# A change to a kernel

A Trainium2 kernel in raw Bass. Each change is traced through the code before it is run; then its result is given, and at the end why.

## The inputs

From the reference program:

~~~python
D_MODEL = 1024
BATCH = 1
SEQ = 128
DEPTH = 1
DEC_BATCH = 1
DEC_SEQ = 2048
PAST_LEN = 128
GRID_W = 64
D_HYENA = 512
D_RET = 512
N_RET_HEADS = 4
RET_HEAD_DIM = D_RET // N_RET_HEADS
RET_CHUNK = 128
SHORT_CONV = 3
FILTER_EMB = 33
FILTER_HIDDEN = 64
N_EXPERTS = 16
EC_CAPACITY_FACTOR = 2
D_EXPERT = 1024
ROPE_BASE = 10000.0
EPS = 1e-6
IN_COLS = 3 * D_HYENA + 4 * D_RET + 2 * D_MODEL
kernel_name = "hybrid_hyena_retention_ec_dit_step"
F32 = jnp.float32
~~~

The reference program's inputs, by name, type and shape:

~~~text
x_prompt: float32 [1, 128, 1024]
x_sample: float32 [1, 2048, 1024]
state_ret_fwd: float32 [1, 1, 4, 128, 128]
state_ret_bwd: float32 [1, 1, 4, 128, 128]
c: float32 [1, 1024]
c_ctx: float32 [1024]
w_mod: float32 [1, 1024, 6144]
b_mod: float32 [1, 6144]
norm1_g: float32 [1, 1024]
w_in: float32 [1, 1024, 5632]
hy_conv_w: float32 [1, 3, 1536]
hy_conv_b: float32 [1, 1536]
hy_f_w1: float32 [1, 33, 64]
hy_f_b1: float32 [1, 64]
hy_f_freq: float32 [1, 64]
hy_f_w2: float32 [1, 64, 64]
hy_f_b2: float32 [1, 64]
hy_f_w3: float32 [1, 64, 1024]
hy_decay: float32 [1, 1024]
hy_bias: float32 [1, 512]
ret_decay_fwd: float32 [1, 4]
ret_decay_bwd: float32 [1, 4]
ret_gn_g: float32 [1, 512]
w_hy_o: float32 [1, 512, 1024]
w_ret_o: float32 [1, 512, 1024]
w_out: float32 [1, 1024, 1024]
norm2_g: float32 [1, 1024]
w_router: float32 [1, 1024, 16]
w_e_gate: float32 [1, 16, 1024, 1024]
w_e_up: float32 [1, 16, 1024, 1024]
w_e_down: float32 [1, 16, 1024, 1024]
norm_f_g: float32 [1024]
~~~

## The kernel

This version passes the check below. Parts that the changes do not touch are left out, as marked.

~~~python
import numpy as np
import concourse.bass as bass
from concourse import mybir
from contextlib import ExitStack
F32 = mybir.dt.float32
I32 = mybir.dt.int32
BF16 = mybir.dt.bfloat16
F32R = mybir.dt.float32r
ALU = mybir.AluOpType
ACT = mybir.ActivationFunctionType
AX = mybir.AxisListType
P = 128
DM = 1024
KT = DM // P
LAT, CTX = 2048, 128
NLAT = LAT // P
# ... lines 17 to 21 left out
NE, CAP, CCAP = 16, 2 * LAT // 16, 2 * CTX // 16
# ... lines 23 to 26 left out
GRID_W = 64
class Steps:
    def __init__(self, sem, steps):
        self.sem = sem
# ... lines 31 to 34 left out
    def at(self, rnd, step):
        return (rnd + 2) * self.k + self.steps.index(step) + 1
    def inc(self, step):
        assert self.steps[self.next % self.k] == step, (self.steps[self.next % self.k], step)
        self.next += 1
        return self.sem, 1
# ... lines 41 to 54 left out
def makers(nc, ctx, s, phase):
    sb = lambda n, sh, dt=F32: ctx.enter_context(nc.sbuf_tensor(f"{phase}_{n}", sh, dt))
    pb = lambda n, sh: ctx.enter_context(nc.psum_tensor(f"{phase}_{n}", sh, F32))
    def sem(n):
        s["own"].append(s["stack"].enter_context(nc.semaphore(f"{phase}_{n}")))
        return s["own"][-1]
# ... lines 61 to 64 left out
        for sem in each if isinstance(each, list) else [each]:
            sp.sem_inc(sem, HAD)
def retire(sp, s):
    for sem in s["last"]:
# ... lines 69 to 71 left out
def constants():
    f8 = np.float64
    c = {}
    c["ident"] = np.eye(P)
    def position_features(pos, L):
        t = pos / (L - 1)
        ang = (2 * np.pi * pos / L)[:, None] * np.linspace(1e-4, 15, 16)[None, :]
        return np.concatenate([t[:, None], np.cos(ang), -np.sin(ang)], axis=1).T, t
    n2, j = np.meshgrid(np.arange(N2), np.arange(K1), indexing="ij")
    ahead, behind = (32 * j + n2).ravel().astype(f8), (LAT - 32 * j - n2).ravel().astype(f8)
    zf, tf = position_features(ahead, LAT)
    zb, tb = position_features(behind, LAT)
    cf, ctf = position_features(np.arange(CTX, dtype=f8), CTX)
    cb, ctb = position_features(CTX - np.arange(CTX, dtype=f8), CTX)
# ... lines 86 to 91 left out
    n1, k1 = np.arange(P)[:, None], np.arange(K1)[None, :]
    ph = -2 * np.pi * n1 * (k1 + 0.5) / P
    f1 = np.stack([np.cos(ph), np.sin(ph)], axis=2).reshape(P, P)
    f1[64:] *= -1.0
    c["f1"] = f1
    up = np.zeros((P, 2, P))
    up[:64, 0], up[64:, 1] = f1[:64], f1[:64]
    c["f1u"] = up.reshape(P, 2 * P)
    n2, k2 = np.arange(N2), np.arange(N2)
    tg = np.zeros((PAIRS, P, 384))
    for p in range(PAIRS):
        for b in range(2):
            kk = 2 * p + b
            ph = -2 * np.pi * (n2[:, None] * (kk + 0.5) / 4096 + n2[:, None] * k2[None, :] / N2)
# ... lines 106 to 115 left out
    n1, k1 = np.arange(K1)[None, :], np.arange(K1)[:, None]
    ph = 2 * np.pi * n1 * (k1 + 0.5) / P
    c["f2"] = (np.stack([np.cos(ph), -np.sin(ph)], axis=1) * (2.0 / 4096)).reshape(P, K1)
    n, k = np.arange(256)[:, None], np.arange(P)[None, :]
    ph = -2 * np.pi * n * (k + 0.5) / 256
    cc = np.concatenate([np.cos(ph), np.sin(ph)], 1)
    cc[128:] *= -1.0
    c["cf"] = np.concatenate([cc[:128], cc[128:]], 1)
    ph = 2 * np.pi * np.arange(P)[None, :] * (np.arange(P)[:, None] + 0.5) / 256
    c["ci"] = np.concatenate([np.cos(ph), -np.sin(ph)], 1) * (2.0 / 256)
    inv = 10000.0 ** (-np.arange(32) / 32.0)
    pos = np.arange(LAT)
    ar, ac = (pos // GRID_W)[:, None] * inv, (pos % GRID_W)[:, None] * inv
    cos = np.concatenate([np.cos(ar), np.cos(ar), np.cos(ac), np.cos(ac)], 1)
    sin = np.concatenate([-np.sin(ar), np.sin(ar), -np.sin(ac), np.sin(ac)], 1)
    cos = np.concatenate([cos, np.ones((CTX, P))])
    sin = np.concatenate([sin, np.zeros((CTX, P))])
    c["rope"] = np.concatenate([cos, sin, cos * HD ** -0.5, sin * HD ** -0.5], 1).reshape(NT, P, 512)
    j, i = np.arange(P)[:, None], np.arange(P)[None, :]
    c["dist"] = np.concatenate([np.maximum(i - j, 0), np.maximum(j - i, 0),
                                np.broadcast_to(i + 1, (P, P)), np.broadcast_to(P - i, (P, P))], 1)
    c["expo"] = np.concatenate([P - 1 - j, j], 1)
    q = np.arange(P)
# ... lines 139 to 144 stand in the diff
TWO_PI_A, TWO_PI_B = 6.28125, 1.93500518798828125e-3
TWO_PI_C = 2 * np.pi - TWO_PI_A - TWO_PI_B
ROUND = 1.5 * 2.0 ** 23
def phase_filters(nc, d, s):
    CH, WB = 12, 3
    CHUNKS = [(512 * b, min(512, TOK - 512 * b)) for b in range(5)]
    with ExitStack() as ctx:
        sb, pb, sem, counted = makers(nc, ctx, s, "filters")
        wm = sb("wm", [P, WB, KT, 512])
        cond = sb("cond", [P, KT, 2])
# ... lines 155 to 158 left out
        parts = sb("parts", [P, 2, 512])
# ... lines 160 to 169 left out
        f1 = sb("f1", [P, P])
# ... lines 171 to 189 left out
        PM, VM = counted("pe_mod", ["parts"]), counted("dve_mod", ["parts"])
# ... lines 191 to 199 left out
        with nc.Block() as block:
            @block.sync
            def _(sp):
# ... lines 203 to 206 left out
                for h, (r1, r2) in enumerate(((0, 0), (33, 64))):
# ... lines 208 to 213 left out
                for dst, src in ((w3, "f_w3"), (negt, "negt"), (f1, "f1"), (cf, "cf"), (bias0, "hy_bias")):
                    sp.dma_start(dst[:], d[src]).then_inc(ld, 16)
# ... lines 216 to 221 left out
                sp.dma_start(s["ident"][:], d["ident"]).then_inc(lc, 16)
                def chunk(t):
                    if t >= WB:
                        sp.wait_ge(PM.sem, PM.at(t - WB, "parts"))
# ... lines 226 to 244 left out
            def _(pe):
                for steps in (PL, PM, PR, PT, PS):
                    steps.give(pe)
                def layer(n, w, src):
# ... lines 249 to 252 left out
                    pe.matmul(pa[:, b, 0:m], w[:], src[:, at:at + m], start=True, stop=True).then_inc(*PL.inc("z"))
                def mod_parts(t):
                    pe.wait_ge(wld[t % WB], 16 * (t // WB + 1))
                    pe.wait_ge(VM.sem, VM.at(t - 2, "parts"))
# ... lines 257 to 260 left out
                    mm.then_inc(*PM.inc("parts"))
                def mod_row(t):
                    pe.wait_ge(VM.sem, VM.at(t, "parts"))
                    pe.wait_ge(VR.sem, VR.at(t - 1, "row"))
                    pe.matmul(pmt[0:2, :], sel[:], parts[:, t % 2, :], start=True, stop=True).then_inc(*PR.inc("row"))
# ... lines 266 to 314 left out
            def _(act):
# ... lines 316 to 329 left out
                def sine(n):
# ... lines 331 to 336 left out
                    for h in range(2):
                        rows = slice(64 * h, 64 * h + 64)
                        if b < 4:
                            to = hid2[rows, 8 * b:8 * b + 8, 64 * h:64 * h + 64]
# ... lines 341 to 371 left out
            def _(v):
# ... lines 373 to 379 left out
                v.tensor_tensor(fb[:], fcol[:, 0:3:2], fcol[:, 1:2].broadcast_to([P, 2]), ALU.mult).then_inc(bar, 1)
                def reduced(n):
# ... lines 382 to 384 left out
                    v.tensor_scalar(r, a, float(1 / (2 * np.pi)), ROUND, ALU.mult, ALU.add).then_inc(*VL.inc("r"))
                    v.wait_ge(VL.sem, VL.at(n, "r"))
                    v.tensor_scalar(r, r, -ROUND, None, ALU.add).then_inc(*VL.inc("q"))
                    v.wait_ge(VL.sem, VL.at(n, "q"))
                    v.scalar_tensor_tensor(a, r, -TWO_PI_A, a, ALU.mult, ALU.add).then_inc(*VL.inc("a"))
                    v.wait_ge(VL.sem, VL.at(n, "a"))
                    v.scalar_tensor_tensor(a, r, -TWO_PI_B, a, ALU.mult, ALU.add).then_inc(*VL.inc("b"))
                    v.wait_ge(VL.sem, VL.at(n, "b"))
                    v.scalar_tensor_tensor(r, r, -TWO_PI_C, a, ALU.mult, ALU.add).then_inc(*VL.inc("c"))
                    v.wait_ge(VL.sem, VL.at(n, "c"))
                    v.tensor_scalar(a, r, 3.1415925, -3.1415925, ALU.min, ALU.max).then_inc(*VL.inc("m"))
                def mod_parts(t):
                    v.wait_ge(PM.sem, PM.at(t, "parts"))
                    v.wait_ge(PR.sem, PR.at(t - 2, "row"))
                    v.tensor_copy(parts[:, t % 2, :], pm[:, t % 2, :]).then_inc(*VM.inc("parts"))
                def mod_row(t):
                    v.wait_ge(PR.sem, PR.at(t, "row"))
                    cut = slice(512 * t, 512 * t + 512)
                    v.tensor_tensor(mrow[:, cut], pmt[0:2, :], bmod[:, cut], ALU.add).then_inc(*VR.inc("row"))
                def taps_of(t):
# ... lines 405 to 414 left out
                    v.tensor_tensor(taps[0:1, t % 2, :], taps[0:1, t % 2, :], bias0[:], ALU.add).then_inc(*VT.inc("taps"))
# ... lines 416 to 482 left out
    sb = lambda n, sh, dt=F32: ctx.enter_context(nc.sbuf_tensor(n, sh, dt))
    return {
        "own": [], "last": [], "stack": ExitStack(), "last_stack": ExitStack(),
        "ident": sb("ident", [P, P]),
        "scale1": sb("scale1", [P, KT, 2]),
        "shift1": sb("shift1", [P, KT, 2]),
        "aff": sb("aff", [P, NT, NE]),
    }
def log_decays_vector(v, lg, raw, tmp, done_a, done_v):
# ... lines 492 to 494 left out
    v.tensor_scalar(w, y, 1.0, None, ALU.add).then_inc(done_v, 1)
    v.wait_ge(done_a, 2)
    v.tensor_scalar(a, w, -1.0, 1e-30, ALU.add, ALU.max).then_inc(done_v, 1)
# ... lines 498 to 503 left out
    v.tensor_tensor(e, e, a, ALU.add).then_inc(done_v, 1)
# ... lines 505 to 514 left out
def phase_tokens(nc, d, s):
    with ExitStack() as ctx:
        sb, pb, sem, counted = makers(nc, ctx, s, "tokens")
# ... lines 518 to 548 left out
        ldw, ldc = [sem(f"ld_w{n}") for n in range(3)], sem("ld_c")
# ... lines 550 to 571 left out
        with nc.Block() as block:
            @block.sync
            def _(sp):
                had(sp, hst, qst, vst, kst, sst)
                sp.dma_start(raw[:], d["ret_decay"].partition_broadcast(P)).then_inc(ldc, 16)
                sp.dma_start(expo[:], d["expo"]).then_inc(ldc, 16)
                sp.dma_start(gn[:], d["ret_gn_g"].partition_broadcast(P)).then_inc(ldc, 16)
                sp.dma_start(state[:, 0, :], d["state_f"]).then_inc(ldc, 16)
# ... lines 580 to 622 left out
                sp.wait_ge(ldc, 64)
# ... lines 624 to 628 left out
                for h in range(2):
# ... lines 630 to 633 left out
                    sp.wait_ge(sst[h], 16 * (NLAT // 2) + HAD)
# ... lines 635 to 691 left out
            def _(act):
# ... lines 693 to 699 left out
                act.activation(dec[:], lg[:], ACT.Exp, scale=float(P)).then_inc(cs, 1)
# ... lines 701 to 752 left out
            def _(v):
# ... lines 754 to 756 left out
                v.wait_ge(ldc, 64)
                log_decays_vector(v, lg, raw, tmp, ca, cv)
                v.wait_ge(cs, 4)
                def front(t, h, cond, k):
# ... lines 761 to 763 left out
                    for m in range(KT // 2, KT):
                        v.tensor_scalar(hT[:, m, :], tp[:, P * m:P * m + P], s["scale1"][:, m, cond:cond + 1],
                                        s["shift1"][:, m, cond:cond + 1], ALU.mult, ALU.add).then_inc(*VF.inc(f"h{m}"))
# ... lines 767 to 775 left out
                def turn(t, h, k, n, name):
# ... lines 777 to 792 left out
                    v.tensor_tensor(qk[:, n, :], cosm[:], sinm[:], ALU.add).then_inc(*VB.inc(name))
# ... lines 794 to 796 left out
                def back_2(t, h, k):
# ... lines 798 to 801 left out
                    for e in range(HEADS):
# ... lines 803 to 805 left out
                        else:
                            v.wait_ge(VB.sem, VB.at(t - 1, f"s{e}"))
                            v.scalar_tensor_tensor(state[:, 1 - h, cut], state[:, h, cut], dec[:, e:e + 1],
                                                   pq[2][:, cut], ALU.mult, ALU.add).then_inc(*VB.inc(f"s{e}"))
# ... lines 810 to 829 left out
            def _(g):
                GB.give(g)
                g.wait_ge(cs, 4)
                g.wait_ge(ldc, 64)
# ... lines 834 to 851 left out
def phase_hyena_in(nc, d, s):
    GR = N2 // 4
    with ExitStack() as ctx:
        sb, pb, sem, counted = makers(nc, ctx, s, "hyin")
# ... lines 856 to 864 left out
        f1 = sb("f1u", [P, 2 * P])
# ... lines 866 to 883 left out
        ldc = sem("ld_hyc")
# ... lines 885 to 893 left out
        with nc.Block() as block:
            @block.sync
            def _(sp):
                had(sp, xst, cst, ust)
                sp.dma_start(conv[:], d["conv"].rearrange("i p z k -> p i z k")).then_inc(ldc, 16)
                sp.dma_start(f1[:], d["f1u"]).then_inc(ldc, 16)
# ... lines 900 to 926 left out
            def _(pe):
                PS.give(pe)
                pe.wait_ge(ldc, 32)
                def block_of(i, h, k):
# ... lines 931 to 967 left out
                    pe.transpose(pt[:, 0, 0:P], u[:, LAT:TOK], s["ident"][:]).then_inc(*PS.inc("TC"))
# ... lines 969 to 973 left out
            def _(act):
                AS.give(act)
                AW.give(act)
                act.wait_ge(ldc, 32)
# ... lines 978 to 1009 left out
                for m in range(len(PIECES)):
                    act.wait_ge(hld[m % 4], 16 * (m // 4 + 1))
                    src, at = piece(m)
                    act.activation(at(hh), src, ACT.Copy).then_inc(h_act, 1)
# ... lines 1014 to 1018 left out
            def _(v):
                VS.give(v)
                VW.give(v)
                v.wait_ge(ldc, 32)
# ... lines 1023 to 1028 left out
                def block_of(i):
                    def convolve(m):
                        v.wait_ge(AS.sem, AS.at(i, f"c{m}"))
                        for step, (tap, off) in (("a", (0, 0)), ("b", (2, 2))):
                            if step == "b":
                                v.wait_ge(VS.sem, VS.at(i, f"a{m}"))
                            v.scalar_tensor_tensor(c[:, m % 2, 1:ZW - 1], z[:, off:off + ZW - 2],
                                                   conv[:, take(i, 1), m, tap], c[:, m % 2, 1:ZW - 1],
                                                   ALU.mult, ALU.add).then_inc(*VS.inc(f"{step}{m}"))
# ... lines 1038 to 1060 left out
                for m in range(len(PIECES)):
                    v.wait_ge(h_act, m + 1)
                    src, at = piece(m)
                    v.tensor_tensor(at(hl), src, at(hh).bitcast(F32), ALU.subtract).then_inc(h_dve, 1)
# ... lines 1065 to 1070 left out
def phase_spectrum(nc, d, s):
    SL = 4
    LOOP = PAIRS - SL
    with ExitStack() as ctx:
        sb, pb, sem, counted = makers(nc, ctx, s, "spectrum")
# ... lines 1076 to 1102 left out
        with nc.Block() as block:
# ... lines 1104 to 1126 left out
            def _(pe):
# ... lines 1128 to 1142 left out
                def back(t, m):
                    pe.wait_ge(VS.sem, VS.at(t, "a1"))
# ... lines 1145 to 1188 left out
def phase_hyena_out(nc, d, s):
    with ExitStack() as ctx:
        sb, pb, sem, counted = makers(nc, ctx, s, "hyout")
# ... lines 1192 to 1200 left out
        pr = sb("pr", [P, 4, 512])
        yc = sb("yc", [P, CB, P])
        py = pb("py", [P, 4, 512])
        pc = pb("pc", [P, 3, 512])
        ldc, stc = sem("ld_c4"), sem("st_c4")
# ... lines 1206 to 1210 left out
        with nc.Block() as block:
            @block.sync
            def _(sp):
                had(sp, st)
                for dst, src in ((uc[:], d["uctx"]), (kc[:], d["cspec"].rearrange("a p c -> p a c")), (cf[:], d["cf"]),
                                 (ci[:], d["ci"]), (f2[:], d["f2"]),
                                 (xc[:], d["x2"][:, :, LAT + 2:LAT + 2 + CTX].rearrange("i p c -> p i c"))):
                    sp.dma_start(dst, src).then_inc(ldc, 16)
# ... lines 1219 to 1237 left out
            def _(pe):
                PS.give(pe)
                pe.wait_ge(ldc, 96)
# ... lines 1241 to 1259 left out
            def _(v):
                VS.give(v)
                v.wait_ge(cpe, 1)
                v.wait_ge(ldc, 96)
                for n, (r, k) in enumerate(((0, 0), (1, 1), (0, 1), (1, 0))):
                    v.tensor_tensor(pr[:, n, :], pc[:, r, :], kc[:, k, :], ALU.mult).then_inc(cdv, 1)
                v.wait_ge(cdv, 4)
                v.tensor_tensor(pr[:, 0, :], pr[:, 0, :], pr[:, 1, :], ALU.subtract).then_inc(cdv, 1)
                v.wait_ge(cdv, 5)
                v.tensor_tensor(pr[:, 1, :], pr[:, 2, :], pr[:, 3, :], ALU.add).then_inc(cdv, 1)
# ... lines 1270 to 1282 left out
def phase_retention(nc, d, s):
    SL = 4
    LOOP = 12
    with ExitStack() as ctx:
        sb, pb, sem, counted = makers(nc, ctx, s, "retention")
# ... lines 1288 to 1313 left out
        ldc = sem("ld_c5")
# ... lines 1315 to 1336 left out
        with nc.Block() as block:
            @block.sync
            def _(sp):
                had(sp, st)
                sp.dma_start(raw[:], d["ret_decay"].partition_broadcast(P)).then_inc(ldc, 16)
                sp.dma_start(dist[:].rearrange("p a b -> p (a b)"), d["dist"]).then_inc(ldc, 16)
                sp.dma_start(back_state[:, 0, :], d["state_b"]).then_inc(ldc, 16)
                def load(r, m, k):
                    t = chunk(r)
                    context = isinstance(r, int) and r == NLAT
                    if not (isinstance(r, int) and r < SL):
                        sp.wait_ge(PO.sem, PO.at(r - SL, "o"))
                        sp.wait_ge(VB.sem, VB.at(r - SL, "y"))
                        sp.wait_ge(GB.sem, GB.at(r - SL, "sum"))
# ... lines 1351 to 1366 left out
            def _(pe):
# ... lines 1368 to 1370 left out
                pe.wait_ge(ldc, 48)
# ... lines 1372 to 1379 left out
                def outputs(r, m):
# ... lines 1381 to 1385 left out
                    if not context:
                        pe.wait_ge(GB.sem, GB.at(r - 1, "sum"))
# ... lines 1388 to 1418 left out
            def _(act):
# ... lines 1420 to 1423 left out
                act.wait_ge(ldc, 48)
                act.activation(dec[:], lg[:], ACT.Exp, scale=float(P)).then_inc(cs, 1)
# ... lines 1426 to 1454 left out
            def _(v):
                VF.give(v)
                VB.give(v)
                v.wait_ge(ldc, 48)
# ... lines 1459 to 1463 left out
                for e in range(HEADS):
                    v.scalar_tensor_tensor(mask[:, e, :], dist[:, 1, :], lg[:, 4 + e:5 + e], mask[:, e, :],
                                           ALU.mult, ALU.add).then_inc(cv, 1)
                v.wait_ge(ca, 3)
                v.tensor_tensor(mask[:], mask[:], s["ident"][:].unsqueeze(1).broadcast_to([P, HEADS, P]), ALU.add)\
# ... lines 1469 to 1505 left out
            def _(g):
# ... lines 1507 to 1509 left out
                g.wait_ge(ldc, 48)
# ... lines 1511 to 1518 left out
                def state(r, m, k):
                    h = m % 2
                    g.wait_ge(GB.sem, GB.at(r - 1, "sum"))
# ... lines 1522 to 1527 left out
                    g.tensor_tensor(back_state[:, 1 - h, :], back_state[:, 1 - h, :], kvb[:, m, :], ALU.add)\
                     .then_inc(*GB.inc("sum"))
# ... lines 1530 to 1537 left out
def phase_merge(nc, d, s):
    HC = KT // 2
    ROUNDS = 2 * len(SPANS)
    with ExitStack() as ctx:
        sb, pb, sem, counted = makers(nc, ctx, s, "merge")
# ... lines 1543 to 1555 left out
        py = pb("py6", [P, 2, 2, 512])
# ... lines 1557 to 1576 left out
        with nc.Block() as block:
            @block.sync
            def _(sp):
# ... lines 1580 to 1596 left out
                def projections(c):
                    if c >= HC:
                        sp.wait_ge(PS.sem, PS.at(4, f"yr{c - HC}"))
                    for j, src in enumerate(("w_hy_o", "w_ret_o")):
                        sp.dma_start(wy[:, c % HC, j], d[src][:, :, P * c:P * c + P]).then_inc(wld[c % HC], 16)
# ... lines 1602 to 1610 left out
                for r in range(ROUNDS):
                    half, b = r // 5, r % 5
# ... lines 1613 to 1615 left out
                    for c in range(HC):
# ... lines 1617 to 1621 left out
                        sp.dma_start(d["merged"][:, HC * half + c, at:at + n], m[:, c % 2, 0:n]).then_inc(st[c % 2], 16)
# ... lines 1623 to 1630 left out
            def _(pe):
                PS.give(pe)
                def body(r, half, h, k, n):
                    for c in range(HC):
                        p = c % 2
                        pe.wait_ge(w_dve, HC * half + c + 1)
# ... lines 1637 to 1645 left out
                        pe.wait_ge(wld[c], 32 * (half + 1))
                        if c == 0:
                            pe.wait_ge(yld[h], k * 32 + (64 * half + 32) if h < 2 else 32)
# ... lines 1649 to 1726 left out
def phase_out(nc, d, s):
    LOOP = NLAT - 2
    with ExitStack() as ctx:
        sb, pb, sem, counted = makers(nc, ctx, s, "out")
# ... lines 1731 to 1739 left out
        ml = sb("mT_low", [P, 2, KT, P], F32R)
# ... lines 1741 to 1753 left out
        pr = pb("pr", [P, NE])
# ... lines 1755 to 1769 left out
        with nc.Block() as block:
            @block.sync
            def _(sp):
# ... lines 1773 to 1780 left out
                def stores(t, h, k, more):
                    at, ahead = (t * P, (t + 2) * P) if isinstance(t, int) else (sp.snap(t * P), sp.snap((t + 2) * P))
# ... lines 1783 to 1864 left out
            def _(act):
# ... lines 1866 to 1886 left out
                def router(t, h):
                    act.wait_ge(VR.sem, VR.at(t, "mx"))
                    act.activation(ex[:, h, :], pr[:], ACT.Exp, bias=mx[:, h:h + 1], accum_out=sm[:, h:h + 1])\
                       .then_inc(*AR.inc("ex"))
                front(0, 0, 0)
                for j, (c, k) in enumerate(PIECES):
# ... lines 1893 to 1896 left out
                with act.Fori(0, LOOP // 2, 1) as i:
# ... lines 1898 to 1905 left out
            def _(v):
                VB.give(v)
                v.memset(eps[:], EPS).then_inc(cv, 1)
                def front(t, h):
                    v.wait_ge(AF.sem, AF.at(t, "high"))
                    v.tensor_tensor(ml[:, h].rearrange("p a b -> p (a b)"), mT[:, h].rearrange("p a b -> p (a b)"), mh[:, h].rearrange("p a b -> p (a b)").bitcast(F32),
# ... lines 1912 to 1915 left out
                for j, (c, k) in enumerate(PIECES):
# ... lines 1917 to 1921 left out
                v.scalar_tensor_tensor(scale[:], scale[:], 1.0, gn[:].unsqueeze(1).broadcast_to([P, 2, DM]),
                                       ALU.add, ALU.mult).then_inc(cv, 1)
                v.wait_ge(cv, 2)
                def back(t, h, k, n, more):
# ... lines 1926 to 1929 left out
                    v.tensor_tensor(x[:, h, :], x[:, h, :], t1[:], ALU.add).then_inc(*VB.inc("x"))
# ... lines 1931 to 1937 left out
                    v.tensor_tensor(row[:, h, 0:DM], row[:, h, 0:DM], shift[:, n, :], ALU.add).then_inc(*VB.inc("h2"))
# ... lines 1939 to 1943 left out
                def router(t, h):
                    v.wait_ge(PR.sem, PR.at(t, "r"))
                    v.tensor_reduce(mx[:, h:h + 1], pr[:], AX.X, ALU.max, negate=True).then_inc(*VR.inc("mx"))
# ... lines 1947 to 1949 left out
                    v.tensor_scalar(s["aff"][:, take(t, 1), :].squeeze(1) if isinstance(t, int) else
                                    s["aff"][:, take(t, 1), :], ex[:, h, :], sm[:, h:h + 1], None, ALU.mult)\
                     .then_inc(*VR.inc("aff"))
# ... lines 1953 to 1955 left out
                with v.Fori(0, LOOP // 2, 1) as i:
# ... lines 1957 to 1959 left out
                for t in range(LOOP + 1, NT + 1):
                    if t < NT:
                        back(t, t % 2, t // 2, int(t == NLAT), t + 2 < NT)
                    router(t - 1, (t - 1) % 2)
SLOTS = CAP + CCAP
GROUPS = [(0, P), (P, P), (CAP, CCAP)]
STREAM = ["g0", "u0"] + sum([[f"g{f}", f"u{f}", f"d{f - 1}"] for f in range(1, KT)], []) + [f"d{KT - 1}"]
NS = len(STREAM)
LEAD = 2
RINGS = {"gu": 4, "d": 4}
STAGES = {"gu": 4, "d": KT}
CUT = DM // 4
def place(name):
    return ("d", int(name[1])) if name[0] == "d" else ("gu", 2 * int(name[1]) + (name[0] == "u"))
def named(kind, n):
# ... lines 1975 to 1981 stand in the diff
        wh = {kind: sb(f"w_high_{kind}", [P, RINGS[kind], DM], F32R) for kind in RINGS}
        wl = {kind: sb(f"w_low_{kind}", [P, RINGS[kind], DM], F32R) for kind in RINGS}
# ... lines 1984 to 1993 stand in the diff
        below = sb("below", [P, NLAT, CAP], BF16)
        below_c = sb("below_c", [P, CCAP], BF16)
        ones = sb("ones", [P, 1], BF16)
        ids = sb("ids", [P, 2, 3], I32)
        sids = sb("sids", [P, 2, 3], I32)
        vals = sb("vals", [P, 2, 3])
        xs = sb("xg", [P, 3, ROW])
        xh = sb("xT_high", [P, 2, KT, SLOTS], F32R)
        xl = sb("xT_low", [P, 2, KT, SLOTS], F32R)
        act_g = sb("act_g", [P, SLOTS])
        full = sb("full", [P, 2, CAP])
        full_c = sb("full_context", [P, KT, CCAP])
        hh = sb("hid_high", [P, 2, CAP], F32R)
        hl = sb("hid_low", [P, 2, CAP], F32R)
        warm = sb("silu_first", [P, 1])
# ... lines 2009 to 2028 stand in the diff
        Q1 = counted("pe_route", ["prob", "above", "ahead", "slots", "pos"])
        PW = counted("pe_stream", STREAM + ["context"])
        PI = counted("pe_ids", ["ids"])
        PX = counted("pe_xT", [f"x{k}" for k in range(KT)])
        PD = counted("pe_dn", [f"d{n}" for n in range(4)])
        AW, VW = counted("act_high", STREAM), counted("dve_low", STREAM)
        AG = counted("act_g", [f"g{f}" for f in range(KT)])
        AX, VX = (counted(f"{n}_xT", [f"x{k}" for k in range(KT)]) for n in ("act", "dve"))
        VG = counted("dve_hid", [f"{n}{f}" for f in range(KT) for n in "mcl"])
        AH = counted("act_hid", [f"h{f}" for f in range(KT)])
        AC = counted("act_ctx", [f"c{j}" for j in range(4)])
        VM = counted("dve_below", [f"m{n}" for n in range(NLAT)] + ["mc"])
# ... lines 2041 to 2043 left out
        LOOP = NE - 2
        def experts(eng, body):
            with eng.Fori(0, LOOP // 2, 1) as i:
                for h in range(2):
                    body(i * 2 + h, h, i, True, True)
            for e in range(LOOP, NE):
                body(e, e % 2, e // 2, e + 1 < NE, e + 2 < NE)
        def ahead(e, at):
            return (e, at) if at < NS else (e + 1, at - NS)
        def back(e, kind, n):
            return (e, named(kind, n)) if n >= 0 else (e - 1, named(kind, n + COUNT[kind]))
# ... lines 2055 to 2060 stand in the diff
                    sp.dma_start(gate2[:, n, :], d["mod"][n:n + 1, 5 * DM:6 * DM].partition_broadcast(P)).then_inc(ldc, 16)
                def loads(e):
                    for at, name in enumerate(STREAM):
                        kind, n = place(name)
                        j = n % STAGES[kind]
                        r, freed = back(e, kind, n - STAGES[kind])
                        sp.wait_ge(VW.sem, VW.at(r, freed))
                        if kind == "d":
                            sp.wait_ge(PW.sem, PW.at(r, "context"))
                        sp.dma_start(raw[kind][:, j:j + 1, :], d["w_stream"][take(e * NS + at, 1)].rearrange("e p c -> p e c"))\
                          .then_inc(rld[kind][j], 16)
                with sp.Fori(0, NE, 1) as e:
                    loads(e)
                sp.wait_ge(PW.sem, PW.at(NE - 1, "context"))
                retire(sp, s)
            @block.tensor
            def _(pe):
                for steps in (PW, PI, PX, PD):
# ... lines 2079 to 2095 stand in the diff
                    mm = pe.transpose(pr[:, 1, P * n:P * n + P], scan[:, n, :], s["ident"][:])
                mm.then_inc(*Q1.inc("pos"))
                pe.wait_ge(R1.sem, R1.at(0, "ones"))
                def index(e):
                    pe.wait_ge(VM.sem, VM.at(e, "mc"))
                    pe.wait_ge(VI.sem, VI.at(e - 1, "i2"))
                    for half in range(2):
                        for n in range(NLAT):
                            pe.matmul(pi[:, half:half + 1], below[:, n, P * half:P * half + P], ones[:],
                                      start=(n == 0), stop=(n == NLAT - 1))
                    pe.matmul(pi[0:CCAP, 2:3], below_c[:], ones[:], start=True, stop=True).then_inc(*PI.inc("ids"))
                def turn(q, to):
                    for n, (at, m) in enumerate(GROUPS):
                        mm = pe.transpose(to[:, at:at + m], xs[0:m, n, P * q:P * q + P], s["ident"][0:m, 0:m])
# ... lines 2110 to 2115 left out
                def column(e, h, f, name, to):
# ... lines 2117 to 2119 left out
                    for q in range(KT):
                        cut = slice(P * q, P * q + P)
                        mm = product(pe, to[:, 0:SLOTS], (high[:, w, cut], low[:, w, cut]), (xh[:, h, q, :], xl[:, h, q, :]),
# ... lines 2123 to 2140 left out
                def down_context(e):
                    pe.wait_ge(AC.sem, AC.at(e - 1, "c3"))
                    for f in range(KT):
                        for c in range(4):
                            mm = pe.matmul(pcx[32 * c:32 * c + CCAP, 0:CUT], full_c[:, f, :], raw["d"][:, f, CUT * c:CUT * c + CUT],
# ... lines 2146 to 2151 left out
                for q in range(KT):
                    turn(q, bank[:, q, :])
# ... lines 2154 to 2176 left out
            def _(act):
# ... lines 2178 to 2188 left out
                def splits(e, f, more):
                    for at in range(3 * f + LEAD, 3 * f + LEAD + 3):
                        if at < NS or more:
                            r, to = ahead(e, at)
                            yield r, to
                def turned(e, h, q, src):
                    act.wait_ge(PX.sem, PX.at(e, f"x{q}"))
                    act.activation(xh[:, h, q, :], src[:, 0:SLOTS], ACT.Copy).then_inc(*AX.inc(f"x{q}"))
                for at in range(LEAD):
                    split(0, at)
                for q in range(KT):
                    turned(0, 0, q, bank[:, q, :])
                def body(e, h, k, one, two):
                    act.activation(warm[:], s["ident"][:, 0:1], ACT.Silu)
                    for f in range(KT):
                        todo = list(splits(e, f, one))
                        for r, to in todo[0:2]:
                            split(r, to)
                        act.wait_ge(PW.sem, PW.at(e, f"g{f}"))
                        act.wait_ge(VG.sem, VG.at(e, f"c{f - 1}") if f else VG.at(e - 1, f"c{KT - 1}"))
                        act.activation(act_g[:], pg[:, 0:SLOTS], ACT.Silu).then_inc(*AG.inc(f"g{f}"))
# ... lines 2210 to 2213 left out
                        for r, to in todo[2:3]:
                            split(r, to)
# ... lines 2216 to 2222 left out
                    for c in range(4):
                        act.activation(ye[0:CCAP, 2, CUT * c:CUT * c + CUT], pcx[32 * c:32 * c + CCAP, 0:CUT], ACT.Copy)\
                           .then_inc(*AC.inc(f"c{c}"))
                experts(act, body)
            @block.vector
            def _(v):
                for steps in (VG, VM, VI, VX, VK, VD, VW):
                    steps.give(v)
                for steps in (R0, RB, R1):
                    steps.give(v)
                v.memset(arr[:], 0.0).then_inc(*R0.inc("zero"))
                v.wait_ge(R0.sem, R0.at(0, "zero"))
                lat = s["aff"][:, 0:NLAT, :].rearrange("p (g b) e -> p b e g", b=2)
# ... lines 2236 to 2261 stand in the diff
                    v.tensor_scalar(parts(over, n), parts(prob, n), t(n), 0.0, ALU.is_gt, ALU.add,
                                    accum_out=cnt[:, n:n + 1]).then_inc(*R1.inc(name))
                v.wait_ge(Q1.sem, Q1.at(0, "above"))
                v.tensor_tensor(need[:], caps[:], pi[:, 0:2], ALU.subtract).then_inc(*R1.inc("need"))
                for n, name in enumerate(("tl", "tc")):
                    v.tensor_scalar(parts(tie, n), parts(prob, n), t(n), None, ALU.is_equal).then_inc(*R1.inc(name))
                flat = lambda a, n: a[:].rearrange("p a b -> p (a b)")[:, 0:256] if n == 0 else a[:, 2, :]
                def running(src, a, b):
                    for n in range(2):
                        v.tensor_tensor_scan(flat(scan, n), flat(src, n), flat(src, n), 0.0, ALU.add, ALU.bypass)\
                         .then_inc(*R1.inc(f"{a}{n}"))
                    done(f"{a}1")
                    for n in range(2):
                        v.tensor_copy(ends[:, n:n + 1], scan[:, 1 + n, P - 1:P]).then_inc(*R1.inc(f"{b}{n}"))
                done("tc")
                running(tie, "s", "e")
                v.wait_ge(Q1.sem, Q1.at(0, "ahead"))
                v.tensor_tensor(need[:], need[:], pi[:, 0:2], ALU.subtract).then_inc(*R1.inc("lim"))
# ... lines 2280 to 2284 left out
                v.tensor_tensor(tie[:], tie[:], over[:], ALU.add).then_inc(*R1.inc("sel"))
                done("sel")
                running(tie, "p", "f")
                v.wait_ge(Q1.sem, Q1.at(0, "slots"))
                v.tensor_copy(need[:], pi[:, 0:2]).then_inc(*R1.inc("off"))
                done("off")
                for n in range(2):
                    v.tensor_scalar(flat(scan, n), flat(scan, n), need[:, n:n + 1], None, ALU.add)\
                     .then_inc(*R1.inc(f"q{n}"))
                v.wait_ge(Q1.sem, Q1.at(0, "pos"))
                v.tensor_copy(pos[:].rearrange("p a b -> p (a b)"), pr[:, 1, 0:3 * P]).then_inc(*R1.inc("pos"))
                v.memset(ones[:], 1.0).then_inc(*R1.inc("ones"))
                done("ones")
                def passed(e, n):
                    g, b = n // 2, n % 2
                    v.tensor_scalar(below[:, n, :], slot[:], pos[:, b, take(e * 8 + g, 1)], None, ALU.is_ge)\
                     .then_inc(*VM.inc(f"m{n}"))
                def passed_context(e):
                    v.tensor_scalar(below_c[:], slot[:, 0:CCAP], pos[:, 2, take(e * 8, 1)], None, ALU.is_ge)\
                     .then_inc(*VM.inc("mc"))
                def numbers(e, h, k):
# ... lines 2306 to 2308 left out
                    v.tensor_copy(ids[:, h, 0:2], pi[:, 0:2]).then_inc(*VI.inc("i0"))
                    v.tensor_scalar(ids[0:CCAP, h, 2:3], pi[0:CCAP, 2:3], float(LAT), None, ALU.add)\
# ... lines 2311 to 2318 left out
                def turned(e, h, q, src):
                    v.wait_ge(AX.sem, AX.at(e, f"x{q}"))
                    v.tensor_tensor(xl[:, h, q, :], src[:, 0:SLOTS], xh[:, h, q, :].bitcast(F32), ALU.subtract)\
                     .then_inc(*VX.inc(f"x{q}"))
                def keep(e, h):
# ... lines 2324 to 2327 left out
                    v.tensor_copy(sids[0:CCAP, h, 2:3], ids[0:CCAP, h, 2:3]).then_inc(*VK.inc("s2"))
                    v.tensor_copy(vals[:, h, 0:2], xs[:, 0:2, take(e + DM, 1)].rearrange("p a b -> p (a b)"))\
                     .then_inc(*VK.inc("v0"))
                    v.tensor_copy(vals[0:CCAP, h, 2:3], xs[0:CCAP, 2, take(e + DM, 1)]).then_inc(*VK.inc("v2"))
                for n in range(NLAT):
# ... lines 2333 to 2336 left out
                for n in range(NLAT):
# ... lines 2338 to 2341 left out
                for q in range(KT):
                    turned(0, 0, q, bank[:, q, :])
                keep(0, 0)
                numbers(1, 1, 0)
                def body(e, h, k, one, two):
                    for f in range(KT):
# ... lines 2348 to 2365 left out
                        v.tensor_tensor(full[:, f % 2, :], pu[:, 0:CAP], act_g[:, 0:CAP], ALU.mult).then_inc(*VG.inc(f"m{f}"))
                        v.tensor_tensor(full_c[:, f, :], pu[:, CAP:SLOTS], act_g[:, CAP:SLOTS], ALU.mult).then_inc(*VG.inc(f"c{f}"))
# ... lines 2368 to 2392 left out
            def _(g):
# ... lines 2394 to 2410 left out
                def body(e, h, k, one, two):
# ... lines 2412 to 2416 left out
                    for n, (at, m) in enumerate(GROUPS):
                        g.indirect_dma_start(d["xacc"], bass.IndirectOffsetOnAxis(ap=sids[0:m, h, n:n + 1], axis=0),
                                             ye[0:m, n, :], None, compute_op=ALU.add).then_inc(sc[h], 16)
# ... lines 2420 to 2422 left out
                for h in range(2):
                    g.wait_ge(sc[h], 48 * NE // 2)
def phase_final(nc, d, s):
    SL = 4
    with ExitStack() as ctx:
        sb, pb, sem, counted = makers(nc, ctx, s, "final")
# ... lines 2429 to 2434 left out
        ldc, cv = sem("ld_cf"), sem("consts_f")
# ... lines 2436 to 2444 left out
        with nc.Block() as block:
            @block.sync
            def _(sp):
# ... lines 2448 to 2454 left out
                sp.dma_start(gf[:], d["norm_f_g"].partition_broadcast(P)).then_inc(ldc, 16)
# ... lines 2456 to 2465 left out
                sp.wait_ge(VS.sem, VS.at(NLAT, "y"))
                sp.dma_start(d["y_prompt"], y[:, 0]).then_inc(st[0], 16)
                for m in range(SL):
                    sp.wait_ge(st[m], 16 * (NLAT // SL + (m == 0)) + HAD)
# ... lines 2470 to 2483 left out
            def _(v):
                VS.give(v)
                v.memset(eps[:], EPS).then_inc(cv, 1)
                v.wait_ge(ldc, 16)
# ... lines 2488 to 2528 left out
~~~

## The check

Each version is built for the chip and then run in the instruction-level simulator with its race detector on. The run must end, and the outputs must be finite and agree with the reference within bounds. A version can fail by a data race, a semaphore race, a deadlock, NaN or inf, wrong values, a read of memory that it has not written, or a refusal by the build. The simulator fills memory that was never written with NaN and refuses most reads of bytes that still belong to an earlier tile. The race detector takes semaphore waits and drains, with what follows from them, as order. Queue order serves between TensorE's matmuls and transposes, except in the row-tile case below; on another engine it does not order a compute instruction's write after an earlier compute instruction's read, whatever the distance. It also counts as data races, when nothing orders them, two engines on one PSUM bank and 32-partition quadrant, reads included; two matmuls from different row tiles of one tiling mode into one bank and quadrant; and two Pool instructions in which different Q7 cores both read or both write the same 16 partitions, the cores being counted from each operand's start partition. A wait on an engine's compute instruction covers its earlier compute instructions. Most reads of SBUF or PSUM bytes last written under another tensor's name are refused, padding included.

## Change 1, to the kernel above

~~~diff
--- before.py
+++ after.py
@@ -139,6 +139,7 @@
     c["seg"] = np.concatenate([(q[:, None] // 8 == q[None, :] // 8), (q[:, None] // 8 == q[None, :] // 8) &
                                (q[:, None] < q[None, :])], 1)
     c["sel"] = (q[:, None] % 32 == np.arange(2)[None, :])
+    c["band"] = (q[:, None] // CCAP == np.arange(8)[None, :])
     c["caps"] = np.broadcast_to(np.array([CAP, CCAP]), (P, 2))
     c["slot"] = np.broadcast_to(np.arange(CAP), (P, CAP))
     return {k: np.ascontiguousarray(v, dtype=np.float32) for k, v in c.items()}
@@ -1975,7 +1976,7 @@
     return f"d{n}" if kind == "d" else f"{'gu'[n % 2]}{n // 2}"
 COUNT = {"gu": 2 * KT, "d": KT}
 def phase_experts(nc, d, s):
-    BITS = 30
+    DIGITS = 15
     with ExitStack() as ctx:
         sb, pb, sem, counted = makers(nc, ctx, s, "experts")
         raw = {kind: sb(f"w_raw_{kind}", [P, STAGES[kind], DM]) for kind in STAGES}
@@ -1984,10 +1985,14 @@
         caps = sb("caps", [P, 2])
         slot = sb("slot", [P, CAP])
         thr = sb("thr", [P, 2], I32)
-        cand = sb("cand", [P, 2], I32)
-        bit = sb("bit", [P, 2], I32)
-        cnt = sb("cnt", [P, 2])
-        met = sb("met", [P, 2], I32)
+        cand = sb("cand", [P, 2, 3], I32)
+        bit = sb("bit", [P, 2, 3], I32)
+        cnt = sb("cnt", [P, 6])
+        met = sb("met", [P, 2, 3])
+        digit = sb("digit", [P, 2])
+        step = sb("step", [P, 2], I32)
+        band = sb("band", [P, 8])
+        few = sb("few", [P, CCAP])
         need = sb("need", [P, 2])
         pos = sb("pos", [P, 3, P])
         ends = sb("ends", [P, 2])
@@ -2009,20 +2014,23 @@
         ye = sb("ye", [P, 3, DM])
         arr, prob, over, tie, scan = (ye[:].rearrange("p a b -> p (a b)")[:, 3 * P * n:3 * P * n + 3 * P]
                                       .rearrange("p (a b) -> p a b", b=P) for n in range(5))
+        spread = ye[:].rearrange("p a b -> p (a b)")[:, 17 * P:18 * P]
+        passing = [[ye[:].rearrange("p a b -> p (a b)")[:, w[j]:w[j] + n] for j in range(3)]
+                   for w, n in (((18 * P, 20 * P, 22 * P), 2 * P), ((9 * P, 10 * P, 11 * P), CCAP))]
         seg = ye[:].rearrange("p a b -> p (a b)")[:, 15 * P:17 * P]
         gate2 = sb("gate2", [P, 2, DM])
         bank = pb("bank9", [P, 8, 512])
         pg, pu, pd, pcx, px = bank[:, 0, :], bank[:, 1, :], bank[:, 2:6, :], bank[:, 6, :], bank[:, 7, :]
-        pr, pi = bank[:, 2:4, :], bank[:, 7, SLOTS:SLOTS + 4]
-        ldc = sem("ld_c9")
+        pr, pi = bank[:, 2:4, :], bank[:, 7, SLOTS:SLOTS + 8]
+        ldc, ldb = sem("ld_c9"), sem("ld_band")
         rld = {kind: [sem(f"ld_raw_{kind}{j}") for j in range(STAGES[kind])] for kind in STAGES}
         ga = sem("gather")
         sc = [sem(f"added{h}") for h in range(2)]
         pc = sem("pool_spare")
         CG, CP = counted("pool_gather", ["carry"]), counted("pool_add", ["before", "added"])
         spare = sb("spare9", [P, 4])
-        R0 = counted("dve_arrange", ["zero", "a0", "a1", "ac", "prob", "thr", "bit"])
-        RB = counted("dve_bits", ["cand", "cl", "cc", "met", "bit", "thr"])
+        R0 = counted("dve_arrange", ["zero", "a0", "a1", "ac", "as", "prob", "few", "thr", "bit"])
+        RB = counted("dve_bits", ["cand", "bit", "count", "ml", "mc", "step", "thr"])
         R1 = counted("dve_slots", ["gl", "gc", "need", "tl", "tc", "s0", "s1", "e0", "e1", "lim", "k0", "k1",
                                           "sel", "p0", "p1", "f0", "f1", "off", "q0", "q1", "pos", "ones"])
         QB = counted("pe_bits", ["sum"])
@@ -2055,6 +2063,7 @@
         with nc.Block() as block:
             @block.sync
             def _(sp):
+                sp.dma_start(band[:], d["band"]).then_inc(ldb, 16)
                 for dst, src in ((seg, d["seg"]), (caps[:], d["caps"]), (slot[:], d["slot"])):
                     sp.dma_start(dst, src).then_inc(ldc, 16)
                 for n in range(2):
@@ -2079,17 +2088,17 @@
                     steps.give(pe)
                 for steps in (QB, Q1):
                     steps.give(pe)
-                pe.wait_ge(R0.sem, R0.at(0, "ac"))
+                pe.wait_ge(R0.sem, R0.at(0, "as"))
                 for n in range(3):
-                    mm = pe.transpose(pr[:, 0, P * n:P * n + P], arr[:, n, :], s["ident"][:])
-                mm.then_inc(*Q1.inc("prob"))
+                    pe.transpose(pr[:, 0, P * n:P * n + P], arr[:, n, :], s["ident"][:])
+                pe.transpose(pr[:, 0, 3 * P:4 * P], spread, s["ident"][:]).then_inc(*Q1.inc("prob"))
                 pe.wait_ge(ldc, 80)
-                with pe.Fori(0, BITS, 1) as i:
-                    pe.wait_ge(RB.sem, RB.at(i, "cc"))
-                    pe.matmul(pi[:, 0:2], seg[:, 0:P], cnt[:], start=True, stop=True).then_inc(*QB.inc("sum"))
-                for name, ready, half, src in (("above", "gc", 0, cnt), ("ahead", "e1", 1, ends), ("slots", "f1", 1, ends)):
+                for i in range(DIGITS):
+                    pe.wait_ge(RB.sem, RB.at(i, "count"))
+                    pe.matmul(pi[:, 0:6], seg[:, 0:P], cnt[:], start=True, stop=True).then_inc(*QB.inc("sum"))
+                for name, ready, half, src in (("above", "gc", 0, cnt[:, 0:2]), ("ahead", "e1", 1, ends[:]), ("slots", "f1", 1, ends[:])):
                     pe.wait_ge(R1.sem, R1.at(0, ready))
-                    pe.matmul(pi[:, 0:2], seg[:, P * half:P * half + P], src[:], start=True, stop=True)\
+                    pe.matmul(pi[:, 0:2], seg[:, P * half:P * half + P], src, start=True, stop=True)\
                       .then_inc(*Q1.inc(name))
                 pe.wait_ge(R1.sem, R1.at(0, "q1"))
                 for n in range(3):
@@ -2236,26 +2245,41 @@
                 for b in range(2):
                     v.tensor_copy(arr[:, b, :].rearrange("p (e g) -> p e g", g=8), lat[:, b]).then_inc(*R0.inc(f"a{b}"))
                 v.tensor_copy(arr[:, 2, 0:P:8], s["aff"][:, NLAT, :]).then_inc(*R0.inc("ac"))
+                v.wait_ge(ldb, 16)
+                v.tensor_tensor(spread.rearrange("p (e g) -> p e g", g=8), s["aff"][:, NLAT, :].unsqueeze(2).broadcast_to([P, NE, 8]),
+                                band[:].unsqueeze(1).broadcast_to([P, NE, 8]), ALU.mult).then_inc(*R0.inc("as"))
                 v.wait_ge(Q1.sem, Q1.at(0, "prob"))
                 v.tensor_copy(prob[:].rearrange("p a b -> p (a b)"), pr[:, 0, 0:3 * P]).then_inc(*R0.inc("prob"))
+                v.tensor_reduce(few[:], pr[:, 0, 3 * P:4 * P].rearrange("p (g t) -> p t g", g=8), mybir.AxisListType.X, ALU.add)\
+                 .then_inc(*R0.inc("few"))
                 v.memset(thr[:], 0).then_inc(*R0.inc("thr"))
-                v.memset(bit[:], 1 << (BITS - 1)).then_inc(*R0.inc("bit"))
+                for j in range(3):
+                    mm = v.memset(bit[:, :, j:j + 1], (j + 1) << (2 * DIGITS - 2))
+                mm.then_inc(*R0.inc("bit"))
                 v.wait_ge(R0.sem, R0.at(0, "bit"))
                 v.wait_ge(ldc, 80)
                 parts = lambda a, n: a[:, 0:2, :] if n == 0 else a[:, 2, :]
-                with v.Fori(0, BITS, 1) as i:
+                flat_l = prob[:].rearrange("p a b -> p (a b)")[:, 0:2 * P]
+                for i in range(DIGITS):
                     v.wait_ge(RB.sem, RB.at(i - 1, "thr"))
-                    v.tensor_tensor(cand[:], thr[:], bit[:], ALU.bitwise_or).then_inc(*RB.inc("cand"))
+                    v.tensor_tensor(cand[:], thr[:].unsqueeze(2).broadcast_to([P, 2, 3]), bit[:], ALU.bitwise_or)\
+                     .then_inc(*RB.inc("cand"))
                     v.wait_ge(RB.sem, RB.at(i, "cand"))
-                    for n, name in enumerate(("cl", "cc")):
-                        v.tensor_scalar(parts(over, n), parts(prob, n), cand[:, n:n + 1].bitcast(F32), 0.0, ALU.is_ge,
-                                        ALU.add, accum_out=cnt[:, n:n + 1]).then_inc(*RB.inc(name))
+                    v.tensor_single_scalar(bit[:], bit[:], 2, ALU.logical_shift_right).then_inc(*RB.inc("bit"))
+                    for n, src in enumerate((flat_l, few[:])):
+                        for j in range(3):
+                            mm = v.tensor_scalar(passing[n][j], src, cand[:, n, j:j + 1].bitcast(F32), 0.0, ALU.is_ge, ALU.add,
+                                                 accum_out=cnt[:, 3 * n + j:3 * n + j + 1])
+                    mm.then_inc(*RB.inc("count"))
                     v.wait_ge(QB.sem, QB.at(i, "sum"))
-                    v.tensor_tensor(met[:], pi[:, 0:2], caps[:], ALU.is_ge).then_inc(*RB.inc("met"))
-                    v.wait_ge(RB.sem, RB.at(i, "met"))
-                    v.tensor_single_scalar(bit[:], bit[:], 1, ALU.logical_shift_right).then_inc(*RB.inc("bit"))
-                    v.copy_predicated(thr[:], met[:], cand[:]).then_inc(*RB.inc("thr"))
-                v.wait_ge(RB.sem, RB.at(BITS - 1, "thr"))
+                    for n, (name, cap) in enumerate((("ml", CAP), ("mc", CCAP))):
+                        v.tensor_scalar(met[:, n, :], pi[:, 3 * n:3 * n + 3], float(cap), 0.0, ALU.is_ge, ALU.add,
+                                        accum_out=digit[:, n:n + 1]).then_inc(*RB.inc(name))
+                    v.wait_ge(RB.sem, RB.at(i, "mc"))
+                    v.tensor_scalar(step[:], digit[:], float(1 << (2 * (DIGITS - 1 - i))), None, ALU.mult).then_inc(*RB.inc("step"))
+                    v.wait_ge(RB.sem, RB.at(i, "step"))
+                    v.tensor_tensor(thr[:], thr[:], step[:], ALU.bitwise_or).then_inc(*RB.inc("thr"))
+                v.wait_ge(RB.sem, RB.at(DIGITS - 1, "thr"))
                 t = lambda n: thr[:, n:n + 1].bitcast(F32)
                 done = lambda name: v.wait_ge(R1.sem, R1.at(0, name))
                 for n, name in enumerate(("gl", "gc")):
~~~

### Trace

**Step 1. The hunks in order.**
- `constants`: adds `c["band"]`, [128, 8], row q one-hot at q // 16 (`CCAP` = 2·128//16 = 16).
- `BITS = 30` becomes `DIGITS = 15`.
- Tiles: `cand`, `bit` and `met` grow to [P,2,3], and `met` turns F32. `cnt` becomes [P,6]. `digit`, `step`, `band` and `few` are new.
- `ye` views: `spread` and the `passing` scratch. `pi` widens from 4 to 8 columns of bank 7. Semaphore `ldb` is new. `R0` gains "as" and "few"; `RB` has new step names.
- sync: a DMA of `band` on `ldb`.
- tensor: a fourth transpose, a Python loop of 15 matmuls on `cnt[:]`, and explicit slices for "above", "ahead", "slots".
- vector: `spread`, `few`, three memsets of `bit`, and a base-4 threshold search.

**Step 2. Overlap inside `ye`.** `ye` is [P,3,1024], 3072 columns or 24P. The views are `arr` 0–3P, `prob` 3–6P, `over` 6–9P, `tie` 9–12P, `scan` 12–15P, `seg` 15–17P. `spread` takes 17–18P, and `passing[0]` takes 18–20P, 20–22P and 22–24P, ending exactly at 3072. `passing[1]` takes 16 columns at 9P, 10P and 11P, inside `tie`. Does anything need `tie` then? Its first printed write is "tl", which follows `v.wait_ge(RB.sem, RB.at(DIGITS - 1, "thr"))`. All these bytes carry the one name `ye`, so no stale-tensor read arises. Later ACT writes such as `ye[0:CCAP, 2, ...]` (16P on) come after PE context products that themselves follow the DVE slot work.

**Step 3. Space.** The growth is 4·16 + 8 + 8 + 32 + 64 = 176 bytes per partition. The printed large tiles come to roughly 203,000 bytes of about 212,992 (with `ROW` near 1040), but some lines are left out. The growth is small.

**Step 4. Loading `band`.** `sp.dma_start(band[:], d["band"]).then_inc(ldb, 16)` is the only increment of `ldb` printed, and `v.wait_ge(ldb, 16)` precedes the only read. A DMA's full 16 means all data has landed, as the Trainium skill says on its DMA page. `ldc` still counts three loads and two `gate2` rows, 5·16 = 80, matching `wait_ge(ldc, 80)`. The code that fills `d` from `constants()` is left out.

**Step 5. `spread` and the fourth transpose.** The output view is [P,16,8]; the inputs are `aff[:, NLAT, :]` broadcast to [P,16,8] and `band` broadcast to [P,16,8]. Token 37 has band 2, so spread[37, e·8+2] = aff[37, e] and its other seven g columns are 0. PE waits `R0.at(0, "as")`, which comes after "zero", "a0", "a1" and "ac", so `arr` is covered too. The output `pr[:, 0, 3 * P:4 * P]` is columns 384–511 of bank 2, so the four transposes fill exactly one 2 KiB bank. "prob" is incremented on the last of them, and MATMULs complete in program order.

**Step 6. `few`.** The view `"p (g t) -> p t g", g=8` is [P,16,8], reduced over X to [P,16]. Row (e,2) at t=5 sums columns 5, 21, 37, … of the transposed row; only column 37 (g=2) is nonzero, so few = aff[37, e]. Adding zeros is exact. VectorE may read PSUM and the accumulation is F32. In this function `AX` is rebound to a counter, but the line names `mybir.AxisListType.X`, so the shadowing does no harm. Eight rows of 16 give all 128 context tokens per expert.

**Step 7. Step order of the counters.** `R0` increments are zero, a0, a1, ac, as, prob, few, thr, bit, equal to the list. Only the third `memset` increments "bit"; a wait covers the earlier ones. `RB` per trip increments cand, bit, count, ml, mc, step, thr, also equal, with k = 7. Trip 0 waits `RB.at(-1, "thr")` = 1·7+7 = 14, the starting credit if `give` supplies 2k (its body is left out, though `(rnd + 2) * self.k` implies it). PE's wait in trip 0 is 2·7+3 = 17, met by the third increment. In trip 7 it is 9·7+3 = 66, and in trip 14 it is 16·7+3 = 115. The final thr value is 119. QB moves by one per trip. PE waits for count i, DVE for sum i; no cycle.

**Step 8. The search numerically.** `bit` starts at 1, 2 and 3 shifted by 28; 3<<28 = 805306368 is exact in fp32. Trip 0 tries those three patterns. The shift by 2 gives 26 next, trip 7 uses shift 14, and trip 14 uses shift 0. Could a candidate be NaN? The largest is below 2^30, the pattern of 2.0. Pass counts fall monotonically with the candidate, so the number of candidates with count ≥ cap is the digit. `step` = digit · 2^(2(14−i)): trip 0 at most 3·2^28, trip 14 at most 3, all exact in F32 and within int32. The OR lands in two clear bits. This is the same threshold as 30 single bits give.

**Step 9. Columns of `cnt`.** `cnt[:, 3n+j]` holds latent in 0–2 and context in 3–5. `seg[:, 0:P]` sums over the eight rows of an expert into `pi[:, 0:6]`, bank 7 columns 272–277, within the new width of 8. The compare reads `pi[:, 3n:3n+3]` with `CAP` = 256 or `CCAP` = 16. All six columns are written before the first matmul, since "count" sits on the sixth. Afterwards "gl" and "gc" rewrite columns 0 and 1, and "above" reads `cnt[:, 0:2]`, which matches its [P,2] output.

**Step 10. Hazards within and between trips.** Is `bit` shifted while "cand" still reads it? `v.wait_ge(RB.sem, RB.at(i, "cand"))` stands between. The next "cand" read waits for the previous "thr", later than "bit". `cand` is rewritten after the six counts read it: PE's sum waited for "count", and DVE waited for the sum. `cnt` is rewritten after that sum as well. `digit` is read after "mc", which covers "ml"; `step` after its own wait. `thr` in place follows the cand wait. Repeated writes to `met` and `passing` are separated by the thr wait at the loop head.

**Step 11. Banks.** Could PE write bank 7 while DVE reads it? Sum i+1 needs count i+1, issued after thr i, which waited for step i and mc i, the latter being the last reader. Bank 2 is read for "prob" and "few" before any RB count, and PE's next write there is `turn`, long after R1. "pos" goes to bank 3. No pairing overlaps.

**Step 12. Operand legality and later code.** Pointer scalars are [P,1] slices of `cand` bitcast to F32; outputs and `accum_out` are F32. Bitwise operations have int32 on every side. All operands start at partition 0, so the two-input quadrant hazard on the Trainium skill's VectorE page is not met. `prob[:, 2]` still carries context values in rows e·8 for "gc" and "tc". `thr` is identical across an expert's eight rows, so row e·8 finds its threshold with bit-equal values.

**Step 13. Weighing.** No fault was found. The riskiest new access is the scratch writing of `passing` and the rewriting of `cand` and `cnt` in each trip; `v.wait_ge(QB.sem, QB.at(i, "sum"))`, after PE's wait on "count", closes it. What remains is left-out code: how `d` gains `band`, and any unseen use of 17P–24P of `ye`. The forecast is a pass.

Verdict before the run: it passes the check (chance of passing: 88 in 100).

### Result

The version passed the check.

## Why change 1 passed

A near version failed with a data race:

~~~text
RaceCondition: Single-core race (core 0)
WRITE(experts_ye) without proper synchronization with prior op WRITE(experts_ye) which is DVE instruction #1385, but this WRITE is only synchronized with DVE instructions through #1383.
Prior Instruction I-14717 : DVE TensorScalarPtr out=[dt.float32@experts_ye_set+768:[[3072, 128], [1, 256]], dt.float32@experts_cnt_set:[[6, 128], [1, 1]]] in=[dt.float32@experts_ye_set+384:[[3072, 128], [1, 256]], dt.float32@experts_cand_set:[[6, 128], [1, 1]], 0] op0=AluOpType.is_ge reverse0=False op1=AluOpType.add reverse1=False apply_transpose=False is_tensor_scalar_addr=False is_scalar_tensor_tensor=False is_tensor_tensor_scan=False negate_second_output=False 
[cut]
~~~

From that version to this one:

~~~diff
--- before.py
+++ after.py
@@ -2015,5 +2015,7 @@
         arr, prob, over, tie, scan = (ye[:].rearrange("p a b -> p (a b)")[:, 3 * P * n:3 * P * n + 3 * P]
                                       .rearrange("p (a b) -> p a b", b=P) for n in range(5))
-        spread, passing = (ye[:].rearrange("p a b -> p (a b)")[:, 17 * P + P * n:18 * P + P * n] for n in range(2))
+        spread = ye[:].rearrange("p a b -> p (a b)")[:, 17 * P:18 * P]
+        passing = [[ye[:].rearrange("p a b -> p (a b)")[:, w[j]:w[j] + n] for j in range(3)]
+                   for w, n in (((18 * P, 20 * P, 22 * P), 2 * P), ((9 * P, 10 * P, 11 * P), CCAP))]
         seg = ye[:].rearrange("p a b -> p (a b)")[:, 15 * P:17 * P]
         gate2 = sb("gate2", [P, 2, DM])
@@ -2258,5 +2260,5 @@
                 v.wait_ge(ldc, 80)
                 parts = lambda a, n: a[:, 0:2, :] if n == 0 else a[:, 2, :]
-                passed_l, passed_c = over[:, 0:2, :], passing[:, 0:CCAP]
+                flat_l = prob[:].rearrange("p a b -> p (a b)")[:, 0:2 * P]
                 for i in range(DIGITS):
                     v.wait_ge(RB.sem, RB.at(i - 1, "thr"))
@@ -2265,7 +2267,7 @@
                     v.wait_ge(RB.sem, RB.at(i, "cand"))
                     v.tensor_single_scalar(bit[:], bit[:], 2, ALU.logical_shift_right).then_inc(*RB.inc("bit"))
-                    for n, (src, to) in enumerate(((parts(prob, 0), passed_l), (few[:], passed_c))):
+                    for n, src in enumerate((flat_l, few[:])):
                         for j in range(3):
-                            mm = v.tensor_scalar(to, src, cand[:, n, j:j + 1].bitcast(F32), 0.0, ALU.is_ge, ALU.add,
+                            mm = v.tensor_scalar(passing[n][j], src, cand[:, n, j:j + 1].bitcast(F32), 0.0, ALU.is_ge, ALU.add,
                                                  accum_out=cnt[:, 3 * n + j:3 * n + j + 1])
                     mm.then_inc(*RB.inc("count"))
~~~

The easiest place to break is the six unwaited `tensor_scalar` counts in one trip. Each must write a full elementwise result that nothing reads, besides its `cnt` column. Here `passing[n][j]` gives each its own bytes of `ye`: 256 columns at `18 * P`, `20 * P` and `22 * P`, and 16 columns at `9 * P`, `10 * P` and `11 * P`. None of these overlap, and the `cnt` columns differ too. The next trip's rewrite follows `v.wait_ge(QB.sem, QB.at(i, "sum"))` and the "thr" wait.

The near version sent all three j of one n to the same `to`. The message's prior write, #1385, goes to `experts_ye_set+768` (6·128, the start of `over`, which is `passed_l`) and to `cnt` column 0. That is n = 0, j = 0. The order known to the second write ends at #1383, likely the "cand" instruction; the second write, whose text is cut, is likely j = 1.

The deciding rule comes from the message and the check: two DVE writes to the same bytes need a wait or an explicit drain between them, and queue order does not serve. The earlier bit search wrote each part of `over` once per trip and waited for "thr" before the next write.

On a chip. No chip run of this version is shown, and a pass in the simulator leaves that open.

The trace in hindsight. The forecast was right. Step 2 decided it, by setting out the six `passing` ranges, though it never said that the three j writes need separate bytes. Step 13 is false where it says of the `passing` scratch that the "sum" wait "closes it": that wait comes after all six writes and orders only the next trip; the near version fails with the same wait. Within a trip the distinct ranges of `passing[n][j]` close it. Step 10 covers `passing` only between trips. The other numbers recount correctly, among them 176 bytes, 17, 66, 115 and 119. Steps 3, 4 and 7 rested partly on left-out lines (space, how `d` gains `band`, `give`); the pass settles these for this build and the simulator.

To carry over. When one counting instruction becomes several unwaited ones on VectorE, check that the discarded elementwise outputs, as well as the accumulator columns, go to separate bytes within a trip, and that a wait precedes their reuse in the next.
